# A change to a kernel

A Trainium2 kernel in Tile for eight cores. Each change is traced through the code before it is run; then its result is given, and at the end why.

## The inputs

From the reference program:

~~~python
D_MODEL = 1024
BATCH = 1
SEQ = 512
DEPTH = 1
NORM_EPS = 1e-6
D_FF = 2816
ATTN_HEAD_DIM = 64
ATTN_HEADS_PER_GROUP = 4
ATTN_GROUPS = ((128, 1), (512, 4), (2048, 16))
N_ATTN_GROUPS = 3
ATTN_WIDTH = N_ATTN_GROUPS * ATTN_HEADS_PER_GROUP * ATTN_HEAD_DIM
ATTN_OUT_WIDTH = ATTN_HEADS_PER_GROUP * ATTN_HEAD_DIM
ROPE_THETA = 500000.0
ROPE_DIM = ATTN_HEAD_DIM // 4
RWKV_HEAD_DIM = 64
RWKV_WIDTH = D_MODEL
RWKV_HEADS = RWKV_WIDTH // RWKV_HEAD_DIM
DECAY_LORA = 64
ICLR_LORA = 64
GATE_LORA = 160
RWKV_GN_EPS = 64e-5
RWKV_STREAM = 3 * RWKV_WIDTH + DECAY_LORA + ICLR_LORA + GATE_LORA
IN_COLS = 3 * ATTN_WIDTH + RWKV_STREAM + 2 * D_MODEL
kernel_name = 'hybrid_dilated_attn_rwkv7_macaron'
_drawn_inputs = setup_float32
def setup_float32(seed: int = 0) -> dict:
    key = jax.random.key(0)
    ks = iter(jax.random.split(key, 40))
    f32 = jnp.float32
    def nrm(shape, scale):
        return jax.random.normal(next(ks), shape, f32) * scale
    def gain(shape):
        return 1.0 + 0.05 * jax.random.normal(next(ks), shape, f32)
    L, D, F = DEPTH, D_MODEL, D_FF
    RW, H, N = RWKV_WIDTH, RWKV_HEADS, RWKV_HEAD_DIM
    return {
        'x': nrm((BATCH, SEQ, D), 1.0),
        'ffn1_norm': gain((L, D)),
        'ffn1_w_gate': nrm((L, D, F), D ** -0.5),
        'ffn1_w_up': nrm((L, D, F), D ** -0.5),
        'ffn1_w_down': nrm((L, F, D), F ** -0.5),
        'mix_norm': gain((L, D)),
        'w_in': nrm((L, D, IN_COLS), D ** -0.5),
        'gate_bias': nrm((L, 2 * D), 0.1),
        'attn_w_up': nrm((L, ATTN_OUT_WIDTH, D), ATTN_OUT_WIDTH ** -0.5),
        'rwkv_mu': jax.random.uniform(next(ks), (L, RWKV_STREAM), f32),
        'rwkv_w0': jax.random.uniform(next(ks), (L, RW), f32, -6.0, -1.0),
        'rwkv_w2': nrm((L, DECAY_LORA, RW), 0.1 * DECAY_LORA ** -0.5),
        'rwkv_a0': nrm((L, RW), 0.1),
        'rwkv_a2': nrm((L, ICLR_LORA, RW), 0.1 * ICLR_LORA ** -0.5),
        'rwkv_g2': nrm((L, GATE_LORA, RW), GATE_LORA ** -0.5),
        'rwkv_k_k': 0.85 + 0.05 * jax.random.normal(next(ks), (L, RW), f32),
        'rwkv_k_a': gain((L, RW)),
        'rwkv_r_k': nrm((L, H, N), 0.1),
        'rwkv_ln_w': gain((L, RW)),
        'rwkv_ln_b': nrm((L, RW), 0.02),
        'rwkv_w_out': nrm((L, RW, D), RW ** -0.5),
        'w_o': nrm((L, D, D), D ** -0.5),
        'ffn2_norm': gain((L, D)),
        'ffn2_w_gate': nrm((L, D, F), D ** -0.5),
        'ffn2_w_up': nrm((L, D, F), D ** -0.5),
        'ffn2_w_down': nrm((L, F, D), F ** -0.5),
        'final_norm': gain((D,)),
    }
def setup_float32(seed=0):
    import zlib
    import numpy as np
    out = dict(_drawn_inputs(seed))
    spreads = {}
    factors = {'gate_bias': 4.987,
     'rwkv_w2': 8.0,
     'rwkv_a0': 4.375,
     'rwkv_a2': 4.751,
     'rwkv_k_k': 4.424,
     'rwkv_k_a': 3.643,
     'rwkv_ln_w': 4.351,
     'rwkv_ln_b': 8.0,
     'ffn2_norm': 2.961}
    for name, (base, spread) in spreads.items():
        noise = np.random.default_rng([zlib.crc32(name.encode()), seed]).standard_normal(out[name].shape)
        drawn = base * np.exp(spread * noise) if base else spread * noise
        out[name] = jnp.asarray(drawn.astype(out[name].dtype))
    for name, factor in factors.items():
        out[name] = (out[name] * factor).astype(out[name].dtype)
    return out
def setup_inputs():
    return {k: jnp.asarray(v).astype(jnp.bfloat16) for k, v in setup_float32(0).items()}
~~~

## The kernel

This version passes the check below. Parts that the changes do not touch are left out, as marked.

~~~python
import numpy as np
import concourse.bass as bass
from concourse import mybir
FP = mybir.dt.float32
BF = mybir.dt.bfloat16
AF = mybir.ActivationFunctionType
OP = mybir.AluOpType
ALL = ("core_a", "core_b", "hbm")
GROUPS = [list(range(8))]
DBG_NAMES = []
DBG = False
S, D, F = 512, 1024, 2816
FC = F // 8
EPS = 1e-6
GN_EPS = 64e-5
EXPM05 = float(np.exp(-0.5))
PIECES = ((0, 128), (128, 128), (256, 96))
C_R, C_K, C_V, C_L, C_G = 2304, 3328, 4352, 5376, 5664
def input_shard_spec():
    col3 = (None, None, ALL)
    row2 = (None, ALL)
    return {
        "ffn1_w_gate": col3, "ffn1_w_up": col3, "ffn1_w_down": col3,
        "ffn2_w_gate": col3, "ffn2_w_up": col3, "ffn2_w_down": col3,
        "attn_w_up": col3, "rwkv_w2": col3, "rwkv_a2": col3, "rwkv_g2": col3,
        "rwkv_w_out": col3, "w_o": col3,
        "rwkv_w0": row2, "rwkv_a0": row2, "rwkv_k_k": row2, "rwkv_k_a": row2,
        "rwkv_ln_w": row2, "rwkv_ln_b": row2, "mix_norm": row2, "ffn2_norm": row2,
        "rwkv_r_k": (None, ALL, None), "final_norm": (ALL,),
    }
def _bf16(a):
    import ml_dtypes
    return np.ascontiguousarray(a).astype(ml_dtypes.bfloat16)
def _constants():
# ... lines 35 to 51 left out
    P, J = pl[:, None], i64[None, :]
# ... lines 53 to 68 left out
    def rope(pos):
        ang = pos[None, :].astype(np.float64) * inv[:, None]
        c = np.ones((64, len(pos)))
        s = np.zeros((64, len(pos)))
        c[0:8] = c[8:16] = np.cos(ang)
        s[0:8] = s[8:16] = np.sin(ang)
        return np.concatenate([c, c], 0), np.concatenate([s, s], 0)
# ... lines 76 to 94 left out
def kernel(tc, ins, outs):
    nc = tc.nc
    V, A, T, G, SP = nc.vector, nc.scalar, nc.tensor, nc.gpsimd, nc.sync
# ... lines 98 to 101 left out
    HS = (slice(0, 64), slice(64, 128))
    PAT = "R p f -> S p R f"
    LNEXP = "natural_log_exp_and_others"
    def dbg(name, ap):
        if DBG:
            t = nc.dram_tensor("dbg_" + name, list(ap.shape), ap.dtype)
            DBG_NAMES.append("dbg_" + name)
            SP.dma_start(out=t[tuple(slice(None) for _ in ap.shape)], in_=ap)
    ET = mybir.EngineType
    def after(inst, *others, sync=False):
        cls = mybir.DependencyClass.Sync if sync else mybir.DependencyClass.NoSync
        for o in others:
            tc.add_manual_dep(inst.ins, o.ins.name, mybir.DependencyInfo(cls, mybir.DependencyReason.SCHED_ONLY), reason="order")
        return inst
    from contextlib import ExitStack
    with ExitStack() as es:
        sb = es.enter_context(tc.sbuf_pool(name="sb", bufs=1))
        wk = es.enter_context(tc.sbuf_pool(name="wk", bufs=2))
        ps = es.enter_context(tc.psum_pool(name="ps", bufs=1))
        pcur = [sb]
        def st(shape, dt, name, tag=None, pool=None):
            return (pool or pcur[0]).tile(shape, dt, name=name, tag=tag or name)
        def scope(name):
            return tc.sbuf_pool(name=name, bufs=1, reuse_waits="tile")
        def pj(shape=(128, 512), dt=FP):
            return ps.tile(list(shape), dt, name="pj", tag="pj", bufs=3)
        def pkk(shape=(128, 512), dt=FP):
            return ps.tile(list(shape), dt, name="pkk", tag="pkk", bufs=1)
        def ph(H, shape=(128, 512), dt=FP):
            return ps.tile(list(shape), dt, name=f"ph{H}", tag=f"ph{H}", bufs=2)
# ... lines 132 to 136 left out
        half_g = G.snap(pidg % 2)
# ... lines 138 to 157 left out
        def vload(names, ap, n=128):
            i = len(vidx)
            for q, nm in enumerate(names):
                vidx[nm] = i + q
            G.dma_start(out=vrow[i:i + len(names), 0:n], in_=ap)
# ... lines 163 to 170 left out
        def load_down(name, src, pool, deps=None):
            w = st([128, 3, 8, 128], BF, name, pool=pool)
            v = src.rearrange("(r f) d -> f r d", r=8)
            for i, (o, n) in enumerate(PIECES):
                d = SP.dma_start(out=w[0:n, i, :, :], in_=v[o:o + n, :, :])
                if deps:
                    after(d, *deps, sync=True)
            return w
        wd1 = load_down("wd1", ins["ffn1_w_down"][0], p1p)
        cm = st([128, main_np.shape[1]], BF, "cm")
        def K(name):
            o, n = offs[name]
            return cm[:, o:o + n]
        win = ins["w_in"][0].rearrange("(k p) c -> p k c", p=128)
        w_lora = st([128, 8, 288], BF, "w_lora")
# ... lines 186 to 188 left out
        def mm(out, lhsT, rhs, start=True, stop=True):
            return T.matmul(out, lhsT=lhsT, rhs=rhs, start=start, stop=stop)
# ... lines 191 to 193 left out
        def rsqrt(out, in_, ei, scale=1.0):
            a = A.activation(out, in_, AF.Ln, scale=scale, bias=eps[0:in_.shape[0], ei:ei + 1])
            b = A.activation(out, out, AF.Exp, scale=-0.5)
            return a, b
        def coll(bufs, sems):
            return tc.collective(replica_groups=GROUPS, shared_outs=bufs, sems=sems)
        def send(cc, sem, out, in_, pat=PAT):
            inc = cc.remote_dma_broadcast_einops(out, in_, remote_sem=sem, repeat=pat)
            cc.wait_inc(sem, inc, acquire=[out])
# ... lines 203 to 214 left out
        for t in range(4):
            junk = wk.tile([128, 1024], BF, name="junk", tag="b2k", bufs=2)
# ... lines 217 to 229 left out
        def token_scales():
            for q in range(2):
                mm(pr1[:], onesf[:], dg[:, q].rearrange("p a b -> p (a b)"), q == 0, q == 1)
            V.tensor_copy(rsb1[:], pr1[:])
        def ffn_hidden(cc, sems, halls, h, wgu, rsb, tag, first, mid=None):
            sit = iter(sems)
            for i, (o, n) in enumerate(PIECES):
                pg, pu = pj(), pj()
                PH = ((pg, o), (pu, FC + o))
# ... lines 239 to 250 left out
                sg = wk.tile([128, 512], BF, name="sg", tag="sg")
                hid = wk.tile([128, 512], BF, name="hid" + tag, tag=f"hid{i}", bufs=1)
                gs = wk.tile([128, 512], FP, name="gs", tag="f32", bufs=2)
# ... lines 254 to 266 left out
        def send_ss(cc, sem, x, ssall, n=512):
            sq = wk.tile([128, 512], BF, name="sq", tag="sq")
            pq = ph(1, [1, 512])
            sso = wk.tile([1, 512], BF, name="sso", tag="sso", bufs=1)
            hv = [slice(c0, c0 + 256) for c0 in range(0, n, 256)]
            for c in hv:
                A.activation(sq[:, c], x[:, c], AF.Square)
                mm(pq[0:1, c], ones_c[:], sq[:, c])
            for c in hv:
                last = V.tensor_copy(sso[:, c], pq[0:1, c])
            send(cc, sem, ssall, sso[:, 0:n], "R p f -> S (R p) f")
            return last
        def token_rs(ssall, out, n=512):
            pb = ph(0)
            mm(pb[:, 0:n], ones16[:], ssall[:, 0:n])
            t = wk.tile([128, 512], FP, name="lnrs", tag="f32", bufs=2)
            a = A.activation(t[:, 0:n], pb[:, 0:n], AF.Ln, bias=eps[:, 0:1])
            return pb, (a, A.activation(out, t[:, 0:n], AF.Exp, scale=-0.5))
        xall = st([128, 8, 512], BF, "xall")
# ... lines 286 to 290 left out
        vd = st([128, 8], FP, "vd")
        def vc(name, n=128):
            i = vidx[name]
            return vec[0:n, i:i + 1]
        with coll([h[:] for h in halls] + [xall[:], ssall[:]], 7) as cc:
# ... lines 296 to 306 left out
            for i, nm in enumerate(("rwkv_w0", "rwkv_a0", "rwkv_k_a")):
                V.tensor_scalar(vd[:, i:i + 1], vc(nm), 0.5, None, OP.mult)
            V.tensor_scalar(vd[:, 3:4], vc("rwkv_k_a"), -0.5, 1.0, OP.mult, OP.add)
            V.tensor_scalar(vd[:, 4:5], vc("gbA"), 0.5, None, OP.mult)
            V.tensor_scalar(vd[:, 5:6], vc("gbR"), 0.5, None, OP.mult)
            V.tensor_scalar(vd[:, 6:7], vc("mix_norm"), 0.5, None, OP.mult)
            V.tensor_scalar(vd[:, 7:8], vc("ffn2_norm"), 0.5, None, OP.mult)
            xog = st([128, 512], FP, "xog", pool=p1p)
            V.tensor_scalar(xog[:], xoT[:], vc("mix_norm"), None, OP.mult)
            om = st([128, 8], FP, "om", pool=sb)
            for i, nm in enumerate(("mu_r", "mu_v", "mu_l1", "mu_l2", "mu_l0", "mu_k")):
                V.tensor_scalar(om[:, i:i + 1], vc(nm), -1.0, 1.0, OP.mult, OP.add)
            pds = [ph(0, [128, 256]) for _ in range(2)]
            for grp in ((0, 1), (2,)):
                for H in range(2):
# ... lines 322 to 326 left out
            for H in range(2):
                hs = slice(H * 256, (H + 1) * 256)
                f = [lambda: V.scalar_tensor_tensor(xg[:, hs], pds[H][:], vd[:, 6:7], xog[:, hs], OP.mult, OP.add),
                     lambda: V.scalar_tensor_tensor(x1[:, hs], pds[H][:], 0.5, xoT[:, hs], OP.mult, OP.add)]
                for g_ in f if H == 0 else f[::-1]:
                    g_()
                send(cc, cc.sems[4 + H], xall[:, :, hs], xg[:, hs])
            dbg("x1", x1[:])
            ssi = send_ss(cc, cc.sems[6], x1, ssall[:])
        def late(out, in_):
            after(SP.dma_start(out=out, in_=in_), ssi, sync=True)
# ... lines 338 to 341 left out
        def load_at(sls):
            for sl, (part, g) in sls:
                late(w_at[:, :, sl, :], win[:, :, bass.ds(j_sp * 64 + part * 768 + g * 256, 64)])
        slots = list(enumerate(((1, 0), (2, 0), (0, 1), (0, 2), (1, 1), (1, 2), (2, 1), (2, 2), (0, 0))))
        late(cm[:], cmain_d[:, :])
        cpc = st([128, pc_np.shape[2]], BF, "cpc")
        late(cpc[:, 0:512], cpc_d[bass.ds(half_sp, 1), :, 0:512].rearrange("a p f -> (a p) f"))
        load_at(slots[:2])
        g2 = st([128, 2, 128], BF, "g2")
        late(g2[:, 0, :], ins["rwkv_g2"][0][0:128, :])
        late(g2[0:32, 1, :], ins["rwkv_g2"][0][128:160, :])
        load_at(slots[2:])
        late(cpc[:, 512:], cpc_d[bass.ds(half_sp, 1), :, 512:].rearrange("a p f -> (a p) f"))
        w_g = st([128, 2, 8, 128], BF, "w_g")
        for i in range(2):
            late(w_g[:, i], win[:, :, bass.ds(pid * 128 + C_G + i * 1024, 128)])
        w_up = st([64, 4, 128], BF, "w_up")
        late(w_up[:], ins["attn_w_up"][0].rearrange("(j p) c -> p j c", p=64))
# ... lines 360 to 371 left out
        x2g = st([128, 512], BF, "x2g")
        x2all = xall
        mall = st([128, 8, 512], BF, "mall")
        ss2all = [st([8, 256], BF, f"ss2all{q}") for q in range(2)]
# ... lines 376 to 379 left out
        atall = st([64, 8, 256], BF, "atall")
        oall = st([128, 8, 512], BF, "oall")
        rsbh = st([128, 512], BF, "rsbh")
        def proj(wfn, n=128, rhs=None, out=None, src=None):
            p = pj() if out is None else out
            for k in range(8):
                mm(p[0:n, :] if out is None else p, wfn(k), src[:, k, :] if rhs is None else rhs(k), k == 0, k == 7)
            return p
        c3 = lambda ap: ap.rearrange("p (m i) -> p m i", i=64)
        rmask = st([128, 8, 64], BF, "rmask")
        G.memset(rmask[:], 1.0)
# ... lines 391 to 395 left out
        blkr = st([128, 128], BF, "blkr")
        G.tensor_scalar(blkr[:], blk, vc("r_k"), None, OP.mult)
        tha = st([128, 512], BF, "tha")
        cs = st([128, 512], FP, "cs")
# ... lines 400 to 407 left out
        def raw(p, wfn, H):
            for k in range(8):
                r = mm(p[:, H * 256:(H + 1) * 256], wfn(k), xall[:, k, H * 256:(H + 1) * 256], k == 0, k == 7)
            return r
        WL, WK, WR, WV = (lambda k: w_lora[:, k, 0:128]), (lambda k: w_rkv[:, 0, k, :]), (lambda k: w_rkv[:, 1, k, :]), (lambda k: w_rkv[:, 2, k, :])
        ml, mk_, mr, mv = vc("mu_l0"), vc("mu_k"), vc("mu_r"), vc("mu_v")
        ol, ok_, or_, ov = om[:, 4:5], om[:, 5:6], om[:, 0:1], om[:, 1:2]
        mae = tc.manual_schedule(engines={ET.Activation, ET.DVE, ET.Pool})
        mae.__enter__()
        HB = (slice(0, 256), slice(256, 512))
        rz = st([128, 512], BF, "rz")
        vz = st([128, 512], BF, "vz")
        cosp, sinp = cpc[:, 0:256], cpc[:, 256:512]
        rsq = st([128, 256], BF, "rsq")
        cosr = st([128, 256], BF, "cosr")
        sinr = st([128, 256], BF, "sinr")
        def zs(p, z, cut=False):
            for c in (HB if cut else (slice(0, 512),)):
                V.tensor_tensor(z[:, c], p[:, c], rsbh[:, c], OP.mult)
        def mix_a(q, z, omc, mu, n=128):
            V.tensor_scalar(oall[0:n, q, :], z[0:n, :], omc, None, OP.mult)
            V.tensor_scalar(oall[0:n, q + 1, :], z[0:n, :], mu, None, OP.mult)
        def mix_b(e, q, o, n=128):
            e.tensor_copy(o[0:n, 0:1], oall[0:n, q, 0:1])
            e.tensor_tensor(o[0:n, 1:512], oall[0:n, q, 1:512], oall[0:n, q + 1, 0:511], OP.add)
        def mix(q, z, o, omc, mu):
            mix_a(q, z, omc, mu)
            mix_b(V, q, o)
        zl0 = st([128, 512], BF, "zl0")
        kz = st([128, 512], BF, "kz")
        zr = [wk.tile([128, 512], BF, name="zr", tag="zr", bufs=3) for _ in range(3)]
        p_l, p_k, p_r = pj(), pj(), pj()
        raw(p_l, WL, 0)
        raw(p_k, WK, 0)
        token_rs(ssall, rsbh[:])
        A.preload_act_table_set("exp_and_others")
        raw(p_l, WL, 1)
        zs(p_l, zr[0], True)
        mix(0, zr[0], zl0, ol, ml)
        raw(p_k, WK, 1)
        A.activation(zl0[0:64, :], zl0[0:64, :], AF.Tanh)
        raw(p_r, WR, 0)
        pu_ = ph(0)
        mm(pu_[:], w2[0:64, :], zl0[0:64, :])
        pa_ = ph(1)
        mm(pa_[:], w2[64:128, :], zl0[64:128, :])
        thw = wk.tile([128, 512], FP, name="thw", tag="f32", bufs=2)
        A.activation(thw[:], pu_[:], AF.Tanh, scale=0.5, bias=vd[:, 0:1])
        A.activation(tha[:], pa_[:], AF.Tanh, scale=0.5, bias=vd[:, 1:2])
        A.preload_act_table_set(LNEXP)
        zs(p_k, zr[1])
        mix(2, zr[1], kz, ok_, mk_)
        raw(p_r, WR, 1)
        kk = wk.tile([128, 512], BF, name="kk", tag="kk", bufs=1)
        ksq = wk.tile([128, 512], BF, name="ksq", tag="sq")
        V.tensor_scalar(kk[:], kz[:], vc("rwkv_k_k"), None, OP.mult)
        V.tensor_tensor(ksq[:], kk[:], kk[:], OP.mult)
        lw = wk.tile([128, 512], FP, name="lw", tag="f32", bufs=2)
        V.tensor_scalar(lw[:], thw[:], 1.0, -0.5 * EXPM05, OP.add, OP.mult)
        rm = rmask[:].rearrange("p a b -> p (a b)")
        def scan(H):
            V.tensor_tensor_scan(cs[:, HB[H]], rm[:, HB[H]], lw[:, HB[H]], 0.0, OP.mult, OP.add)
        p_v = pj()
        raw(p_v, WV, 0)
        pk = ph(0)
        mm(pk[:], blk, ksq[:])
        raw(p_v, WV, 1)
        inv = wk.tile([128, 512], FP, name="inv", tag="inv", bufs=1)
        invh = wk.tile([128, 512], BF, name="invh", tag="d", bufs=2)
        nak = wk.tile([128, 512], BF, name="nak", tag="d", bufs=2)
        scan(0)
        V.tensor_scalar(inv[:, HB[0]], pk[:, HB[0]], 1e-24, None, OP.max)
        G.tensor_scalar(nak[:], tha[:], -0.5, -0.5, OP.mult, OP.add)
        G.tensor_scalar(kf[:], tha[:], vd[:, 2:3], vd[:, 3:4], OP.mult, OP.add)
        G.tensor_tensor(kf[:], kf[:], kz[:], OP.mult)
        for H in range(2):
# ... lines 484 to 487 left out
            if H == 0:
                V.tensor_scalar(inv[:, HB[1]], pk[:, HB[1]], 1e-24, None, OP.max)
                scan(1)
                zs(p_r, zr[2])
                mix_a(4, zr[2], or_, mr)
                mix_b(G, 4, rz)
        A.activation(pc[:], c3(cs[:])[:, :, 63], AF.Exp)
        for H in range(2):
# ... lines 496 to 500 left out
        def b4(name, n=4, w=64):
            return K(name).unsqueeze(1).broadcast_to([128, n, w])
        def f4(ap):
            return ap.rearrange("p n h i -> p (n h) i")
        big, bigK, nat, ATs, cur, aoff, az, Wt = [{} for _ in range(8)]
        def tk(H, n, c):
            o = H * 256 + n * 128 + c * 64
            return slice(o, o + 64)
        def b4c(name, o, w, n=2):
            return K(name)[:, o:o + w].unsqueeze(1).broadcast_to([128, n, w])
        def stage_A(H):
            B = st([128, 2, 2, 2, 64], BF, f"big{H}")
            ATc = st([128, 2, 2, 64], BF, f"ATc{H}")
            T0 = st([128, 2, 2, 2, 64], BF, f"T0{H}")
            ps_ = [ph(H, [128, 2, 2, 64]) for _ in range(2)]
            for h in range(2):
                for n in range(2):
                    for c in range(2):
                        t = tk(H, n, c)
                        mm(ps_[h][HS[c], n, 0, :], at[HS[h], t], bt[HS[h], t])
                        mm(ps_[h][HS[c], n, 1, :], bt[HS[h], t], at[HS[h], t])
            return lambda: mask_A(H, B, ATc, T0, ps_)
        def mask_A(H, B, ATc, T0, ps_):
            for h in range(2):
                V.tensor_tensor(B[:, :, h].rearrange("p n a i -> p n (a i)"), ps_[h][:].rearrange("p n a i -> p n (a i)"), b4c("mab", 0, 128), OP.mult)
            big[H] = B
            V.tensor_tensor(f4(ATc[:]), B[:, :, :, 1, :].rearrange("p n h i -> p (n h) i"), b4("m4t"), OP.mult)
            V.tensor_tensor(f4(T0[:, 1]), f4(ATc[:]), b4("eye64"), OP.add)
            ATs[H] = ATc
            cur[H] = T0
        def stage_off(H, s):
            aoff[H, s] = st([128, 2, 2, 64], BF, f"aoff{H}{s}")
            G.tensor_tensor(f4(aoff[H, s][:]), big[H][:, :, :, 1, :].rearrange("p n h i -> p (n h) i"), b4(f"mk{s}"), OP.mult)
        def item_K(H, h):
            if h == 0:
                bigK[H] = st([128, 2, 2, 3, 64], BF, f"bigK{H}")
            p = pkk([128, 2, 3, 64])
            for n in range(2):
                for c in range(2):
                    t = tk(H, n, c)
                    mm(p[HS[c], n, 0, :], kt[HS[h], t], at[HS[h], t])
                    mm(p[HS[c], n, 1, :], kt[HS[h], t], rt[HS[h], t])
                    mm(p[HS[c], n, 2, :], bt[HS[h], t], rt[HS[h], t])
            V.tensor_tensor(bigK[H][:, :, h].rearrange("p n a i -> p n (a i)"), p[:].rearrange("p n a i -> p n (a i)"), b4c("mkr", 0, 192), OP.mult)
        def item_N(H, part):
            if part == 0:
                nat[H] = st([128, 4, 2, 128], BF, f"nat{H}")
            p = pkk([128, 2, 2, 128], BF)
            for q, src in enumerate(((bt, at), (kt, vz))[part]):
                for n in range(2):
                    o = H * 256 + n * 128
                    T.transpose(p[:, q, n, :], src[:, o:o + 128], ident)
            A.copy(nat[H][:, 2 * part:2 * part + 2], p[:])
        def item_Z(H):
            Z = st([128, 2, 2, 64], BF, f"Z{H}")
            p = pkk([128, 2, 2, 64])
            for n in range(2):
                for c in range(2):
                    for h in range(2):
                        mm(p[HS[c], n, h, :], bigK[H][HS[c], n, h, 0, :], nat[H][HS[c], 3, n, HS[h]])
            A.copy(Z[:], p[:])
            az[H] = Z
        def each(H, f):
            for n in range(2):
                for c in range(2):
                    for h in range(2):
                        f(n, c, h)
        def round_X(H, s):
            pX = ph(H, [128, 2, 2, 64])
            T_ = cur[H]
            if s == 1:
                each(H, lambda n, c, h: mm(pX[HS[c], n, h, :], ATs[H][HS[c], n, h, :], big[H][HS[c], n, h, 0, :]))
            else:
                each(H, lambda n, c, h: mm(pX[HS[c], n, h, :], aoff[H, s][HS[c], n, h, :], T_[HS[c], 0, n, h, :]))
            X = wk.tile([128, 2, 2, 64], BF, name="X", tag=f"X{H}", bufs=2)
            V.tensor_tensor(f4(X[:]), f4(pX[:]), b4("eye64"), OP.add)
            return X
        def round_T(H, s, X):
            T_ = cur[H]
            last = s == 32
            pT = ph(H, [128, 2, 2, 2, 64])
            if not last:
                each(H, lambda n, c, h: mm(pT[HS[c], 0, n, h, :], T_[HS[c], 1, n, h, :], X[HS[c], n, h, :]))
            each(H, lambda n, c, h: mm(pT[HS[c], 1, n, h, :], X[HS[c], n, h, :], T_[HS[c], 1, n, h, :]))
            nT = wk.tile([128, 2, 2, 2, 64], BF, name="nT", tag=f"nT{H}", bufs=2)
            q = slice(1, 2) if last else slice(0, 2)
            A.copy(nT[:, q], pT[:, q])
            cur[H] = nT
        MT = st([128, 8, 64], BF, "MT")
        Np = st([128, 8, 64], FP, "Np")
        GT = st([128, 8, 64], BF, "GT")
        Y12 = st([128, 8, 64], BF, "Y12")
        Sst = st([128, 8, 64], BF, "Sst")
        def par(t, H, c):
            return t[:].rearrange("p (H n c) i -> p H n c i", H=2, c=2)[:, H, :, c, :]
        def stage_W(H):
            W = st([128, 2, 2, 2, 64], BF, f"W{H}")
            p = ph(H, [128, 2, 2, 2, 64])
            each(H, lambda n, c, h: mm(p[HS[c], 0, n, h, :], cur[H][HS[c], 1, n, h, :], nat[H][HS[c], 1, n, HS[h]]))
            each(H, lambda n, c, h: mm(p[HS[c], 1, n, h, :], cur[H][HS[c], 1, n, h, :], az[H][HS[c], n, h, :]))
            A.copy(W[:], p[:])
            Wt[H] = W
        def stage_M(H):
            W, N_ = Wt[H], nat[H]
            for c in range(2):
                p = ph(H, [128, 2, 2, 64])
                for n in range(2):
                    for h in range(2):
                        mm(p[HS[h], 0, n, :], W[HS[c], 0, n, h, :], N_[HS[c], 0, n, HS[h]])
                        mm(p[HS[h], 1, n, :], N_[HS[c], 0, n, HS[h]], W[HS[c], 1, n, h, :], True, False)
                        mm(p[HS[h], 1, n, :], N_[HS[c], 2, n, HS[h]], N_[HS[c], 3, n, HS[h]], False, True)
                V.tensor_tensor(par(MT, H, c), p[:, 0], b4("eye64", 2), OP.add)
                pcv = pc[:].rearrange("p (H n c) -> p H n c", H=2, c=2)[:, H, :, c]
                V.tensor_tensor(par(Np, H, c), p[:, 1], pcv.unsqueeze(2).broadcast_to([128, 2, 64]), OP.mult)
        def stage_G(H, c):
            W, N_ = Wt[H], nat[H]
            p = pkk([128, 2, 2, 64])
            for n in range(2):
                for h in range(2):
                    mm(p[HS[h], 0, n, :], W[HS[c], 0, n, h, :], bigK[H][HS[c], n, h, 2, :])
                    mm(p[HS[h], 1, n, :], W[HS[c], 1, n, h, :], bigK[H][HS[c], n, h, 2, :], True, False)
                    mm(p[HS[h], 1, n, :], N_[HS[c], 3, n, HS[h]], bigK[H][HS[c], n, h, 1, :], False, True)
            V.tensor_tensor(par(GT, H, c), p[:, 0], rt[:].rearrange("p (H n c i) -> p H n c i", H=2, c=2, i=64)[:, H, :, c, :], OP.add)
            A.copy(par(Y12, H, c), p[:, 1])
        def state(m):
            if m == 0:
                V.tensor_copy(Sst[:, 1, :], Np[:, 0, :])
                return
            p = ph(m // 4, [128, 64])
            for h in range(2):
                mm(p[HS[h], :], MT[HS[h], m, :], Sst[HS[h], m, :])
            V.scalar_tensor_tensor(Sst[:, m + 1, :], p[:], pc[:, m:m + 1], Np[:, m, :], OP.mult, OP.add)
        orw = st([128, 512], BF, "orw")
        fillers = []
        def stage_Y(H):
            hs = HB[H]
            Yb = st([128, 4, 64], BF, f"Yb{H}")
            p = ph(H, [128, 4, 64])
            for q in range(4):
                m = H * 4 + q
                if m:
                    for h in range(2):
                        mm(p[HS[h], q, :], Sst[HS[h], m, :], GT[HS[h], m, :])
            q0 = 1 if H == 0 else 0
            V.tensor_tensor(Yb[:, q0:4], p[:, q0:4], Y12[:, H * 4 + q0:H * 4 + 4], OP.add)
            if H == 0:
                V.tensor_copy(Yb[:, 0], Y12[:, 0])
            yield
            pce = ph(H, [128, 256])
            mm(pce[:], K("cen"), Yb[:].rearrange("p m i -> p (m i)"))
            ysq = wk.tile([128, 256], BF, name="ysq", tag="ysq")
            A.activation(ysq[:], pce[:], AF.Square)
            yield
            pvv = ph(H, [128, 256])
            mm(pvv[:], K("blkm"), ysq[:])
            rst = wk.tile([128, 256], FP, name="rst", tag="rst")
            rsqrt(rst[:], pvv[:], 1)
            yield
            yn = wk.tile([128, 256], BF, name="yn", tag="yn")
            V.scalar_tensor_tensor(yn[:], pce[:], vc("rwkv_ln_w"), rst[:], OP.mult, OP.mult)
            V.tensor_tensor(yn[:], yn[:], bon[:, hs], OP.add)
            V.tensor_tensor(orw[:, hs], yn[:], gg[:, hs], OP.mult)
            send(cc, sems[H], oall[:, :, hs], orw[:, hs])
        bon = st([128, 512], BF, "bon")
        gg = st([128, 512], BF, "gg")
        ato = st([64, 256], BF, "ato")
        def projg(out, wfn, rhs):
            for q, k in enumerate(range(8)):
                mm(out, wfn(k), rhs(k), q == 0, q == 7)
                yield out.shape[-1] * 0.00052
        kv0 = st([128, 512], BF, "kv0")
        qk = st([128, 2, 256], BF, "qk")
        v12 = st([128, 256], BF, "v12")
        q0 = st([64, 256], BF, "q0")
        qkr = st([128, 512], BF, "qkr")
        q0r = st([64, 256], BF, "q0r")
        k0r = st([64, 512], BF, "k0r")
        v0n = st([128, 4, 64], BF, "v0n")
        v12n = st([128, 2, 128], BF, "v12n")
        amask = lambda rr: cpc[:, 512 + rr * 768:512 + (rr + 1) * 768]
        xv = xall[:].rearrange("p k (l r) -> p k l r", r=4)
        done = set()
        zls = {}
        vjobs = []
        def stream_p():
            xhr = lambda k: xall[:, k, :]
            xqr = lambda k: xv[:, k, :, bass.ds(half_t * 2, 2)].rearrange("p l r -> p r l")
            wsl = lambda a, b: (lambda k: w_at[:, k, a:b, :].rearrange("p a b -> p (a b)"))
            for i, (n, nm_, c0) in enumerate(((128, "mu_l1", 128), (32, "mu_l2", 256))):
                pz = pj()
                yield from projg(pz[0:n, :], lambda k: w_lora[:, k, c0:c0 + n], xhr)
                def job1(pz=pz, n=n, i=i, nm_=nm_):
                    zn = wk.tile([128, 512], BF, name="zn", tag="zr", bufs=3)
                    V.tensor_tensor(zn[0:n, :], pz[0:n, :], rsbh[0:n, :], OP.mult)
                    vjobs.append(lambda: mix_a(2 * i, zn, om[0:n, 2 + i:3 + i], vc(nm_, n), n))
                    vjobs.append(lambda: job2(n, i))
                def job2(n, i):
                    o = st([128, 512], BF, f"zl{i + 1}")
                    mix_b(V, 2 * i, o, n)
                    V.tensor_scalar(o[0:n, :], o[0:n, :], -80.0, None, OP.max)
                    zls[i] = o
                    done.add(f"zl{i}")
                vjobs.append(job1)
            pkv = pj()
            yield from projg(pkv[:], wsl(0, 2), xhr)
            def jkv():
                V.tensor_tensor(kv0[:], pkv[:], rsbh[:], OP.mult)
                done.add("kv0")
            vjobs.append(jkv)
            pqk = pj()
            yield from projg(pqk[:, 0:256], wsl(2, 4), xqr)
            yield from projg(pqk[:, 256:512], wsl(4, 6), xqr)
            A.copy(qk[:].rearrange("p a b -> p (a b)"), pqk[:])
            done.add("qk")
            pqv = pj()
            yield from projg(pqv[:, 0:256], wsl(6, 8), xqr)
            yield from projg(pqv[0:64, 256:512], wsl(8, 9), xqr)
            def jqv():
                V.tensor_tensor(v12[:], pqv[:, 0:256], rsq[:], OP.mult)
                V.tensor_copy(q0[:], pqv[0:64, 256:512])
                done.add("qkv")
            vjobs.append(jqv)
        def rope(x, xo_, n, N, cos, sin, two):
            v = (lambda ap: ap.rearrange("p (a b) -> p a b", a=2)) if two else (lambda ap: ap)
            G.tensor_tensor(v(xo_), v(x), cos, OP.mult)
            p = pj()
            mm(p[0:n, 0:N], K("perm")[0:n, 0:n], x)
            t = wk.tile([128, 512], BF, name="rp", tag="rp")
            V.tensor_tensor(v(t[0:n, 0:N]), v(p[0:n, 0:N]), sin, OP.mult)
            yield
            V.tensor_tensor(xo_, xo_, t[0:n, 0:N], OP.add)
        def stream_q():
            two = lambda ap: ap.unsqueeze(1).broadcast_to([128, 2, 256])
            r1 = rope(qk[:].rearrange("p a b -> p (a b)"), qkr[:], 128, 512, two(cosr[:]), two(sinr[:]), True)
            r2 = rope(q0[:], q0r[:], 64, 256, cosr[0:64], sinr[0:64], False)
            r3 = rope(kv0[0:64, :], k0r[:], 64, 512, K("cosn")[0:64], K("sinn")[0:64], False)
            while "kv0" not in done:
                yield
            yield
            next(r3)
            yield
            pv = pj([128, 4, 64], BF)
            for t in range(4):
                T.transpose(pv[:, t, :], kv0[64:128, t * 128:(t + 1) * 128], ident[64:128, 64:128])
            A.copy(v0n[:], pv[:])
            next(r3, None)
            while "qk" not in done:
                yield
            yield
            next(r1)
            yield
            next(r1, None)
            for g in range(2):
                G.tensor_copy(qz[HS[g], g, :], qkr[HS[g], 0:256])
            while "qkv" not in done:
                yield
            yield
            next(r2)
            yield
            pv = pj([128, 2, 128], BF)
            for t in range(2):
                T.transpose(pv[:, t, :], v12[:, t * 128:(t + 1) * 128], ident)
            A.copy(v12n[:], pv[:])
            next(r2, None)
            yield
            while "gn" not in done:
                yield
            s1 = pj()
            s0 = [pj(), pkk()]
            nm = [wk.tile([128, 8], FP, name="nm", tag="nm") for _ in range(2)]
            for rr in range(2):
                qs = slice(rr * 128, (rr + 1) * 128)
                s1r = s1[:, rr * 256:(rr + 1) * 256]
                mm(s1r, ident, amask(rr)[:, 512:768], True, False)
                for g in range(2):
                    mm(s1r[:, g * 128:(g + 1) * 128], qz[:, g, qs], qkr[:, 256 + rr * 128:256 + (rr + 1) * 128], False, g == 1)
                mm(s0[rr][:], ident, amask(rr)[:, 0:512], True, False)
                mm(s0[rr][:], q0r[:, qs], k0r[:], False, True)
                V.reduce_max(nm[rr][:, 1:2], s1r, axis=mybir.AxisListType.X)
                yield
                V.reduce_max(nm[rr][:, 0:1], s0[rr][:], axis=mybir.AxisListType.X)
                yield
            prs = []
            for rr in range(2):
                n_ = nm[rr]
                pr = wk.tile([128, 768], BF, name="pr", tag="pr")
                prs.append(pr)
                V.tensor_tensor(n_[:, 2:3], n_[:, 0:1], n_[:, 1:2], OP.max)
                V.tensor_scalar(n_[:, 2:3], n_[:, 2:3], -0.125, None, OP.mult)
                for q, (s_, o, w) in enumerate(((s0[rr][:], 0, 512), (s1[:, rr * 256:(rr + 1) * 256], 512, 256))):
                    A.activation(pr[:, o:o + w], s_, AF.Exp, scale=0.125, bias=n_[:, 2:3], accum_out=n_[:, 3 + q:4 + q])
                yield
            pps, prTs = [], []
            for rr in range(2):
                n_ = nm[rr]
                V.tensor_tensor(n_[:, 5:6], n_[:, 3:4], n_[:, 4:5], OP.add)
                V.reciprocal(n_[:, 6:7], n_[:, 5:6])
                V.tensor_scalar(prs[rr][:], prs[rr][:], n_[:, 6:7], None, OP.mult)
                yield
                pp = pj([128, 6, 128], BF)
                for t in range(6):
                    T.transpose(pp[:, t, :], prs[rr][:, t * 128:(t + 1) * 128], ident)
                prT = wk.tile([128, 6, 128], BF, name="prT", tag="prT")
                A.copy(prT[:], pp[:])
                prTs.append(prT)
            yield
            for rr in range(2):
                qs = slice(rr * 128, (rr + 1) * 128)
                pat = pj([64, 128])
                for t in range(6):
                    lv = v0n[:, t, :] if t < 4 else v12n[:, rr, (t - 4) * 64:(t - 3) * 64]
                    mm(pat[:], lv, prTs[rr][:, t, :], t == 0, t == 5)
                V.tensor_copy(ato[:, qs], pat[:])
                yield
            while "cc" not in done:
                yield
            send(cc, sems[2], atall[:], ato[:])
            done.add("att")
        def stream_z():
            for i, n in enumerate((128, 32)):
                while f"zl{i}" not in done:
                    yield
                yield
                ez = wk.tile([128, 512], FP, name="ez", tag="f32", bufs=2)
                z = zls[i]
                A.activation(ez[0:n, :], z[0:n, :], AF.Exp, scale=-1.0)
                yield
# ... lines 828 to 830 left out
                yield
            pg2 = pj()
            mm(pg2[:], g2[:, 0, :], zls[0][:], True, False)
            mm(pg2[:], g2[0:32, 1, :], zls[1][0:32, :], False, True)
            A.copy(gg[:], pg2[:])
            yield
            pbn = pj()
            mm(pbn[:], blkr[:], rk[:])
            V.tensor_tensor(bon[:], pbn[:], vz[:], OP.mult)
            V.tensor_scalar(bon[:], bon[:], vc("rwkv_ln_b"), None, OP.add)
            done.add("z")
        rk = st([128, 512], BF, "rk")
        def rk_():
            G.tensor_tensor(rk[:], rz[:], kf[:], OP.mult)
        sp_, sq_, sz_ = stream_p(), stream_q(), stream_z()
        credit = [0.0]
        def fill(us, q=True):
            if q:
                next(sz_, None)
                if vjobs:
                    vjobs.pop(0)()
                next(sq_, None)
            credit[0] += us
            while credit[0] > 0:
                c = next(sp_, None)
                if c is None:
                    credit[0] = 0.0
                    break
                credit[0] -= c
        fill(2.0, False)
        mA0 = stage_A(0)
        fill(0.5, False)
        mA1 = stage_A(1)
        mA0()
        stage_off(0, 4)
        SS = (1, 4, 8, 16, 32)
        fill(0.6, False)
        X0 = round_X(0, 1)
        mA1()
        stage_off(1, 4)
        def jv1():
            zv = wk.tile([128, 512], BF, name="zr", tag="zr", bufs=3)
            zs(p_v, zv)
            vjobs.insert(0, lambda: (mix_a(6, zv, ov, mv), mix_b(G, 6, vz)))
        vjobs.insert(0, jv1)
        item_N(0, 0)
        item_N(1, 0)
        for H, s_ in ((0, 8), (1, 8)):
            stage_off(H, s_)
        rsv = rsbh[:].rearrange("p (l r) -> p l r", r=4)[:, :, bass.ds(half_g * 2, 2)].rearrange("p l r -> p r l")
        done.add("rz")
        def job_rk():
            V.tensor_tensor(c3(rt[:]), c3(rz[:]), e1[:, :, 1:65], OP.mult)
            V.tensor_tensor(kt[:], kf[:], e2[:], OP.mult)
        def job_pool():
            for H, s_ in ((0, 16), (1, 16), (0, 32), (1, 32)):
                stage_off(H, s_)
            G.tensor_copy(rsq[:].rearrange("p (r l) -> p r l", r=2), rsv)
            G.tensor_tensor(cosr[:], cosp, rsq[:], OP.mult)
            G.tensor_tensor(sinr[:], sinp, rsq[:], OP.mult)
            done.add("rsq")
            rk_()
        jobs = iter([job_rk, lambda: item_K(0, 0), lambda: (item_K(0, 1), job_pool()), lambda: item_K(1, 0),
                     lambda: item_K(1, 1), lambda: item_N(0, 1), lambda: item_N(1, 1), lambda: item_Z(0), lambda: item_Z(1), lambda: None])
        for q, sr in enumerate(SS):
            round_T(0, sr, X0)
            X1 = round_X(1, sr)
            next(jobs)()
            fill(0.5)
            if q < 4:
                X0 = round_X(0, SS[q + 1])
            else:
                stage_W(0)
            round_T(1, sr, X1)
            next(jobs)()
            fill(0.5)
        cc2 = coll([oall[:], mall[:], atall[:], x2all[:], ss2all[0][:], ss2all[1][:]], 9)
        cc = cc2.__enter__()
        sems = list(cc.sems)
        done.add("cc")
        stage_M(0)
        state(0)
        fill(0.5)
        state(1)
        stage_W(1)
        fill(0.5)
        state(2)
        stage_M(1)
        fill(0.5)
        stage_G(0, 0)
        state(3)
        fill(0.5)
        stage_G(0, 1)
        state(4)
        y0 = stage_Y(0)
        next(y0)
        fill(0.3)
        stage_G(1, 0)
        state(5)
        next(y0)
        fill(0.3)
        stage_G(1, 1)
        state(6)
        next(y0)
        fill(0.2)
        y1 = stage_Y(1)
        next(y1)
        while "z" not in done:
            fill(0.4)
        next(y0, None)
        fill(0.2)
        next(y1)
        fill(0.2)
        next(y1)
        next(y1, None)
        done.add("gn")
        while "qkv" not in done:
            fill(0.5)
        gates = []
        for i in range(2):
            pgt = ph(i)
            for k in range(8):
                mm(pgt[:], w_g[:, i, k, :], xall[:, k, :], k == 0, k == 7)
                if k % 4 == 3:
                    next(sq_, None)
            gt = st([128, 512], BF, f"gate{i}")
            V.tensor_tensor(gt[:], pgt[:], rsbh[:], OP.mult)
            gates.append(gt)
        while "att" not in done:
            fill(0.5)
        A.preload_act_table_set("exp_and_others")
        for i in range(2):
            A.activation(gates[i][:], gates[i][:], AF.Tanh, scale=0.5, bias=vd[:, 4 + i:5 + i])
        x1h = st([128, 512], FP, "x1h")
        V.tensor_scalar(x1h[:], x1[:], vc("ffn2_norm"), None, OP.mult)
        pya = pj()
        for hh in range(2):
            for jj in range(4):
                mm(pya[:, hh * 256:(hh + 1) * 256], w_up[:, jj, :], atall[:, 2 * jj + hh, :], jj == 0, jj == 3)
        mA = st([128, 512], BF, "mA")
        V.scalar_tensor_tensor(
            mA[:].rearrange("p (l q) -> p q l", q=4), gates[0][:].rearrange("p (l q) -> p q l", q=4), 1.0,
            pya[:].rearrange("p (q l) -> p q l", q=4), OP.add, OP.mult)
        mg = st([128, 512], BF, "mg")
        for H in range(2):
            hs = slice(H * 256, (H + 1) * 256)
            pyr = ph(H, [128, 256])
            for k in range(8):
                mm(pyr[:], w_out[:, k, :], oall[:, k, hs], k == 0, k == 7)
            mR = wk.tile([128, 256], BF, name="mR", tag="mR")
            V.scalar_tensor_tensor(mR[:], gates[1][:, hs], 1.0, pyr[:], OP.add, OP.mult)
            V.tensor_tensor(mg[:, hs], mA[:, hs], mR[:], OP.add)
            send(cc, sems[3 + H], mall[:, :, hs], mg[:, hs])
        A.preload_act_table_set(LNEXP)
        pxs = []
        for H in range(2):
            px = ph(H, [128, 256])
            for k in range(8):
                mm(px[:], w_o[:, k, :], mall[:, k, HB[H]], k == 0, k == 7)
            pxs.append(px)
        for H in range(2):
            hs = HB[H]
# ... lines 993 to 1008 left out
        def token_scales2():
            H = next(rs_i)
            token_rs(ss2all[H], rsb2[:, H * 256:(H + 1) * 256], 256)
            if H == 1:
                A.preload_act_table_set("silu_and_others")
        if True:
            hid2 = ffn_hidden(cc, sems, halls, x2all, wgu2, rsb2, "b", False, mid=token_scales2)
        pf = [ph(q % 2, [128, 128]) for q in range(4)]
        for t in range(4):
            mm(pf[t][:], x2b[:, t * 128:(t + 1) * 128], K("ident2"), True, False)
        for i, (o, n) in enumerate(PIECES[:2]):
            for r in range(8):
                for t in range(4):
# ... lines 1022 to 1027 left out
        for t in range(4):
            for r in range(8):
                mm(pf[t][:], halls[2][0:n, r, t * 128:(t + 1) * 128], wd2[0:n, 2, r, :], False, r == 7)
            junk = wk.tile([128, 128], BF, name="fj", tag="fj")
# ... lines 1032 to 1049 left out
~~~

## The check

Each version is built for the chip and then run in the instruction-level simulator with its race detector on. The run must end, and the outputs must be finite and agree with the reference within bounds. A version can fail by a data race, a semaphore race, a deadlock, NaN or inf, wrong values, a read of memory that it has not written, or a refusal by the build. The simulator fills memory that was never written with NaN and refuses most reads of bytes that still belong to an earlier tile. Tile gives a tile its slot at its first write; tiles of one tag take their slots in the order in which the code first writes them, while other ready work may be reordered; a deadlock over slots is found when the kernel is built.

## Change 1, to the kernel above

~~~diff
--- before.py
+++ after.py
@@ -682,25 +682,11 @@
         done = set()
         zls = {}
         vjobs = []
+        gates = []
         def stream_p():
             xhr = lambda k: xall[:, k, :]
             xqr = lambda k: xv[:, k, :, bass.ds(half_t * 2, 2)].rearrange("p l r -> p r l")
             wsl = lambda a, b: (lambda k: w_at[:, k, a:b, :].rearrange("p a b -> p (a b)"))
-            for i, (n, nm_, c0) in enumerate(((128, "mu_l1", 128), (32, "mu_l2", 256))):
-                pz = pj()
-                yield from projg(pz[0:n, :], lambda k: w_lora[:, k, c0:c0 + n], xhr)
-                def job1(pz=pz, n=n, i=i, nm_=nm_):
-                    zn = wk.tile([128, 512], BF, name="zn", tag="zr", bufs=3)
-                    V.tensor_tensor(zn[0:n, :], pz[0:n, :], rsbh[0:n, :], OP.mult)
-                    vjobs.append(lambda: mix_a(2 * i, zn, om[0:n, 2 + i:3 + i], vc(nm_, n), n))
-                    vjobs.append(lambda: job2(n, i))
-                def job2(n, i):
-                    o = st([128, 512], BF, f"zl{i + 1}")
-                    mix_b(V, 2 * i, o, n)
-                    V.tensor_scalar(o[0:n, :], o[0:n, :], -80.0, None, OP.max)
-                    zls[i] = o
-                    done.add(f"zl{i}")
-                vjobs.append(job1)
             pkv = pj()
             yield from projg(pkv[:], wsl(0, 2), xhr)
             def jkv():
@@ -720,6 +706,37 @@
                 V.tensor_copy(q0[:], pqv[0:64, 256:512])
                 done.add("qkv")
             vjobs.append(jqv)
+            for i, (n, nm_, c0) in enumerate(((128, "mu_l1", 128), (32, "mu_l2", 256))):
+                if "want" in done:
+                    done.add("open")
+                    while "want" in done:
+                        yield -1
+                pz = pj()
+                yield from projg(pz[0:n, :], lambda k: w_lora[:, k, c0:c0 + n], xhr)
+                def job1(pz=pz, n=n, i=i, nm_=nm_):
+                    zn = wk.tile([128, 512], BF, name="zn", tag="zr", bufs=3)
+                    V.tensor_tensor(zn[0:n, :], pz[0:n, :], rsbh[0:n, :], OP.mult)
+                    vjobs.append(lambda: mix_a(2 * i, zn, om[0:n, 2 + i:3 + i], vc(nm_, n), n))
+                    vjobs.append(lambda: job2(n, i))
+                def job2(n, i):
+                    o = st([128, 512], BF, f"zl{i + 1}")
+                    mix_b(V, 2 * i, o, n)
+                    V.tensor_scalar(o[0:n, :], o[0:n, :], -80.0, None, OP.max)
+                    zls[i] = o
+                    done.add(f"zl{i}")
+                vjobs.append(job1)
+            for i in range(2):
+                if "want" in done:
+                    done.add("open")
+                    while "want" in done:
+                        yield -1
+                pgt = pj()
+                yield from projg(pgt[:], lambda k: w_g[:, i, k, :], xhr)
+                def jg(pgt=pgt):
+                    gt = st([128, 512], BF, f"gate{len(gates)}")
+                    V.tensor_tensor(gt[:], pgt[:], rsbh[:], OP.mult)
+                    gates.append(gt)
+                vjobs.append(jg)
         def rope(x, xo_, n, N, cos, sin, two):
             v = (lambda ap: ap.rearrange("p (a b) -> p a b", a=2)) if two else (lambda ap: ap)
             G.tensor_tensor(v(xo_), v(x), cos, OP.mult)
@@ -754,7 +771,6 @@
                 G.tensor_copy(qz[HS[g], g, :], qkr[HS[g], 0:256])
             while "qkv" not in done:
                 yield
-            yield
             next(r2)
             yield
             pv = pj([128, 2, 128], BF)
@@ -762,11 +778,11 @@
                 T.transpose(pv[:, t, :], v12[:, t * 128:(t + 1) * 128], ident)
             A.copy(v12n[:], pv[:])
             next(r2, None)
-            yield
-            while "gn" not in done:
+            done.add("want")
+            while "open" not in done:
                 yield
             s1 = pj()
-            s0 = [pj(), pkk()]
+            s0 = [pj(), pj()]
             nm = [wk.tile([128, 8], FP, name="nm", tag="nm") for _ in range(2)]
             for rr in range(2):
                 qs = slice(rr * 128, (rr + 1) * 128)
@@ -789,6 +805,8 @@
                 V.tensor_scalar(n_[:, 2:3], n_[:, 2:3], -0.125, None, OP.mult)
                 for q, (s_, o, w) in enumerate(((s0[rr][:], 0, 512), (s1[:, rr * 256:(rr + 1) * 256], 512, 256))):
                     A.activation(pr[:, o:o + w], s_, AF.Exp, scale=0.125, bias=n_[:, 2:3], accum_out=n_[:, 3 + q:4 + q])
+                if rr:
+                    done.discard("want")
                 yield
             pps, prTs = [], []
             for rr in range(2):
@@ -856,6 +874,9 @@
                 if c is None:
                     credit[0] = 0.0
                     break
+                if c < 0:
+                    credit[0] = 0.0
+                    break
                 credit[0] -= c
         fill(2.0, False)
         mA0 = stage_A(0)
@@ -875,20 +896,19 @@
         vjobs.insert(0, jv1)
         item_N(0, 0)
         item_N(1, 0)
+        rsv = rsbh[:].rearrange("p (l r) -> p l r", r=4)[:, :, bass.ds(half_g * 2, 2)].rearrange("p l r -> p r l")
+        done.add("rz")
+        G.tensor_copy(rsq[:].rearrange("p (r l) -> p r l", r=2), rsv)
+        G.tensor_tensor(cosr[:], cosp, rsq[:], OP.mult)
         for H, s_ in ((0, 8), (1, 8)):
             stage_off(H, s_)
-        rsv = rsbh[:].rearrange("p (l r) -> p l r", r=4)[:, :, bass.ds(half_g * 2, 2)].rearrange("p l r -> p r l")
-        done.add("rz")
+        G.tensor_tensor(sinr[:], sinp, rsq[:], OP.mult)
         def job_rk():
             V.tensor_tensor(c3(rt[:]), c3(rz[:]), e1[:, :, 1:65], OP.mult)
             V.tensor_tensor(kt[:], kf[:], e2[:], OP.mult)
         def job_pool():
             for H, s_ in ((0, 16), (1, 16), (0, 32), (1, 32)):
                 stage_off(H, s_)
-            G.tensor_copy(rsq[:].rearrange("p (r l) -> p r l", r=2), rsv)
-            G.tensor_tensor(cosr[:], cosp, rsq[:], OP.mult)
-            G.tensor_tensor(sinr[:], sinp, rsq[:], OP.mult)
-            done.add("rsq")
             rk_()
         jobs = iter([job_rk, lambda: item_K(0, 0), lambda: (item_K(0, 1), job_pool()), lambda: item_K(1, 0),
                      lambda: item_K(1, 1), lambda: item_N(0, 1), lambda: item_N(1, 1), lambda: item_Z(0), lambda: item_Z(1), lambda: None])
@@ -909,31 +929,31 @@
         sems = list(cc.sems)
         done.add("cc")
         stage_M(0)
+        stage_W(1)
         state(0)
-        fill(0.5)
+        fill(0.3)
         state(1)
-        stage_W(1)
-        fill(0.5)
+        stage_M(1)
         state(2)
-        stage_M(1)
-        fill(0.5)
+        fill(0.3)
         stage_G(0, 0)
         state(3)
-        fill(0.5)
+        fill(0.3)
         stage_G(0, 1)
         state(4)
-        y0 = stage_Y(0)
-        next(y0)
         fill(0.3)
         stage_G(1, 0)
         state(5)
+        y0 = stage_Y(0)
         next(y0)
-        fill(0.3)
         stage_G(1, 1)
         state(6)
+        fill(0.3)
         next(y0)
-        fill(0.2)
         y1 = stage_Y(1)
+        next(y1)
+        fill(0.3)
+        next(y0)
         next(y1)
         while "z" not in done:
             fill(0.4)
@@ -941,22 +961,8 @@
         fill(0.2)
         next(y1)
         fill(0.2)
-        next(y1)
         next(y1, None)
-        done.add("gn")
-        while "qkv" not in done:
-            fill(0.5)
-        gates = []
-        for i in range(2):
-            pgt = ph(i)
-            for k in range(8):
-                mm(pgt[:], w_g[:, i, k, :], xall[:, k, :], k == 0, k == 7)
-                if k % 4 == 3:
-                    next(sq_, None)
-            gt = st([128, 512], BF, f"gate{i}")
-            V.tensor_tensor(gt[:], pgt[:], rsbh[:], OP.mult)
-            gates.append(gt)
-        while "att" not in done:
+        while "att" not in done or len(gates) < 2:
             fill(0.5)
         A.preload_act_table_set("exp_and_others")
         for i in range(2):
~~~

### Trace

1. The hunks in order.
 - `gates = []` moves ahead of `stream_p`.
 - In `stream_p` the two LoRA projections (tags pj, zr; scratch `oall`) move behind kv, qk and qv, with a "want"/"open" gate. Two gate projections on pj are added.
 - `stream_q` loses a yield and waits for "open" instead of "gn". `s0[1]` moves from pkk to pj, and "want" is dropped after the last Exp.
 - `fill` breaks on a negative cost.
 - `rsq`, `cosr` and `sinr` are written earlier on Pool.
 - After `cc2.__enter__()` the W/M/G/state/Y order changes and the block of gates on `ph` is removed. The final loop waits for "att" and two gates.

2. Could "want" be set too late, so that "open" never comes? One 512-column matmul costs 512 × 0.00052 = 0.266, and a projection of eight 2.13. The fills before the round loop give 2.0 + 0.5 + 0.6 = 3.1, and round fill k brings 3.1 + 0.5k.
 - kv ends at 2.13, qk at 4.26 (k = 3), qv at 6.39 (k = 7), and the first LoRA at 8.52.
 - vjobs: f1 pops `jv1`, f2 its mix, f3 `jkv`.
 - `stream_q`: f3 sees kv0, f4 starts r3, f5 transposes and sees "qk", f6 starts r1, f7 finishes it. f8 pops `jqv` and starts r2. f9 sets "want" at about 7.6.

 The first LoRA is then in flight. It ends in the second 0.3 fill after the loop (8.1, 8.4, 8.7). The check at i = 1 finds "want", adds "open" and yields −1. No hang there.

3. Can three pj tiles for s1 and s0 block on a held slot? At "open" the first LoRA's `pz` is written and its `job1` is queued. The next fill executes `vjobs.pop(0)()` before `next(sq_, None)`, so the reader of `pz` precedes s1 in code. `stream_p` stays parked while "want" stands. `stream_z` cannot reach `pg2` without zl1, which is the parked projection. The rope and transpose tiles have readers earlier in the code. The three slots come free in code order. "want" is discarded after the last Exp, and the second LoRA's `pz` comes after that.

4. Do the later pj writers mix badly? `pp` and its `A.copy` are in one step, as are `pat` and its copy. A `pz` or `pgt` has its job popped within a few fills, while a further projection takes 2.13 of credit. `jg` has `pgt=pgt` bound, and `w_g[:, i, k, :]` is consumed inside the `yield from`. `gates[0]` and `gates[1]` keep their order by FIFO. That suspicion closes.

5. The reordered recurrence.
 - `stage_W(1)` reads `cur[1]`, `nat[1]` and `az[1]`, all made in the round loop.
 - `stage_M(1)` follows `stage_W(1)` and fills Np 4 to 7 before `state(4)`.
 - `stage_Y(0)` reads Sst 1 to 3 and GT 0 to 3, all earlier.
 - `stage_Y(1)` reads Sst 4 to 7 after `state(6)`, and GT 4 to 7 after both `stage_G(1, c)`.

 y0 gets four nexts and y1 four. For each H, `p` is read before `pvv` needs a slot, and `pce` holds the other of two; no `ph` user intrudes. `bon` and `gg` are read after the "z" loop.

6. The Pool move: `rsq` reads `rsbh`, written by `token_rs` earlier. `cosr` and `sinr` are used at f6 and `rsq` at f8, later than their writes. No printed line waits for "rsq" or "gn" any longer; the omitted lines of `stream_z` stay unjudged.

7. What of the shared buffers? `cc2 = coll([oall[:], mall[:], atall[:], x2all[:], ...], 9)` opens right after the round loop and hands these buffers to the peers. `x2all` is `xall`, which `stream_p` still reads after entry. A peer writes x2all only from its `px`, which needs `mall` from every core. This core's `mg` needs both gates and, through `oall` and `atall`, the streams' results. That chain orders the xall reads before the remote writes.

8. Does the same hold for `oall`? `mix_a` writes `oall[0:n, q, :]` and `oall[0:n, q + 1, :]`, and `mix_b` reads them back, so for the two LoRA pieces blocks 0 to 3 are scratch.
 - In the old order the pieces ended at 2.13 and 4.26. Jobs: f3 `job1`(0), f4 `mix_a`(0), f5 `job2`(0), f6 `job1`(1), f7 `mix_a`(1), f8 `job2`(1). All came before the entry to cc2, which follows f10.
 - In the new order `job1`(0) runs in the third fill after the entry, `mix_a(0, ...)` in the fourth, `job2`(0) in the fifth. The second piece is parked until the Exps are done, so `mix_a(2, ...)` comes later still.

 All these local writes and reads of `oall` now lie after the collective has been opened on it.

9. Does anything order a peer's write after them? The peer runs `send(cc, sems[H], oall[:, :, hs], orw[:, hs])`, a broadcast into its block of every core's `oall`. Its operand comes from `yn` and `gg`, which depend on the peer's own streams and the first collective. It does not depend on anything this core sends after entering cc2: the `atall` and `mall` data are not inputs of `orw`. Unlike step 7 there is no return path.

 The receiver's `cc.wait_inc(sem, inc, acquire=[out])` stands after "z" in this core's code. It orders this core's later reads of `oall` behind the arrival, but holds back no peer. So a core that finishes its LoRA pieces early can write columns 0:256 of block 0 to 3 here while this core is between `mix_a` and `mix_b`. The Trainium skill's overview says that engines are independent and that unsynchronised concurrent access to the same memory is a real hazard.

10. Could the readiness handshake still cover the mixes? The collective takes its buffers at `coll(...)`, so a signal given at entry can only cover accesses before it. How the builder places that signal is not printed; if it were held until the first local `send` into `oall`, the mixes would precede it. No printed line defers it.

11. Forecast. Stream counts, PSUM slots and the recurrence close. The exposed access is the LoRA mix in `oall` after cc2 opened: local accesses and peers' broadcasts to the same bytes with no ordering chain. A race detector should meet that before any wrong value reaches an output. The remaining doubt is the placement of the ready signal.

Verdict before the run: it fails with a data race (chance of passing: 27 in 100).

### Result

The version failed with a data race.

~~~text
concourse.bass_interp.WorkerRaceCondition: Worker process crashed during simulation: 2 (exit code 1), 3 (exit code 1), 5 (exit code 1), 6 (exit code 1), 7 (exit code 1), 8 (exit code 1)
Worker 2 raised bass_rust.RaceCondition: Multi-core race on oall_515: prior op issued by core 1, current op issued by core 0 (detected on core 1)
WRITE(oall_515) without proper synchronization with prior op READ(oall_515) which is core 1 DVE instruction #148, but this WRITE is only synchronized with core 1 DVE instructions through #120.
Prior Instruction I-1467 : DVE TensorCopy out=[dt.bfloat16@zl1_1466_set:[[512, 128], [1, 1]]] in=[dt.bfloat16@oall_515_set:[[4096, 128], [1, 1]]]  layer=timed_kernel
Current Instruction I-1609 :  PL RemoteDMABroadcastHostgenTriggerAnt wait:S[DVE_88]>=177 out=[dt.bfloat16@oall_515_set:[[4096, 128], [512, 8], [1, 256]]] in=[dt.bfloat16@orw_687_set:[[512, 128], [1, 256]]] contiguous_bytes=512 remote_sem=108 remote_sem_name=collective_7_88 local_sem_update=SyncUpdate(sync_type='semaphore', id=132, ant_name='DMAHOSTGEN2_88', update_mode='sem-add-imm', update_value=16, update_reg=None) src_stride_d=0 src_stride_i=262144 src_stride_j=0 dst_stride_s=1024 dst_stride_i=262144 dst_stride_j=0 dim_i=128 dim_j=1 dst_shared=False cce=0 cce_dtype=0 replica_group_size=8 po [cut]
Prior Instruction Traceback:
File "kernel.py", line 951, in kernel
fill(0.3)
File "kernel.py", line 869, in fill
vjobs.pop(0)()
File "kernel.py", line 720, in <lambda>
vjobs.append(lambda: job2(n, i))
File "kernel.py", line 723, in job2
mix_b(V, 2 * i, o, n)
File "kernel.py", line 431, in mix_b
e.tensor_copy(o[0:n, 0:1], oall[0:n, q, 0:1])
~~~

## Trying a fix

Steps 8 and 9 found it. I-1467, core 1's DVE #148, is `mix_b` reading `oall` block 0 into zl1; I-1609 is core 0's `orw` broadcast, ordered only through #120. Both LoRA mixes need scratch outside cc2; tag b2k already has that size.

~~~diff
--- before.py
+++ after.py
@@ -425,10 +425,10 @@
             for c in (HB if cut else (slice(0, 512),)):
                 V.tensor_tensor(z[:, c], p[:, c], rsbh[:, c], OP.mult)
-        def mix_a(q, z, omc, mu, n=128):
-            V.tensor_scalar(oall[0:n, q, :], z[0:n, :], omc, None, OP.mult)
-            V.tensor_scalar(oall[0:n, q + 1, :], z[0:n, :], mu, None, OP.mult)
-        def mix_b(e, q, o, n=128):
-            e.tensor_copy(o[0:n, 0:1], oall[0:n, q, 0:1])
-            e.tensor_tensor(o[0:n, 1:512], oall[0:n, q, 1:512], oall[0:n, q + 1, 0:511], OP.add)
+        def mix_a(q, z, omc, mu, n=128, buf=oall):
+            V.tensor_scalar(buf[0:n, q, :], z[0:n, :], omc, None, OP.mult)
+            V.tensor_scalar(buf[0:n, q + 1, :], z[0:n, :], mu, None, OP.mult)
+        def mix_b(e, q, o, n=128, buf=oall):
+            e.tensor_copy(o[0:n, 0:1], buf[0:n, q, 0:1])
+            e.tensor_tensor(o[0:n, 1:512], buf[0:n, q, 1:512], buf[0:n, q + 1, 0:511], OP.add)
         def mix(q, z, o, omc, mu):
             mix_a(q, z, omc, mu)
@@ -717,9 +717,10 @@
                     zn = wk.tile([128, 512], BF, name="zn", tag="zr", bufs=3)
                     V.tensor_tensor(zn[0:n, :], pz[0:n, :], rsbh[0:n, :], OP.mult)
-                    vjobs.append(lambda: mix_a(2 * i, zn, om[0:n, 2 + i:3 + i], vc(nm_, n), n))
-                    vjobs.append(lambda: job2(n, i))
-                def job2(n, i):
+                    mx = wk.tile([128, 2, 512], BF, name="mx", tag="b2k", bufs=2)
+                    vjobs.append(lambda: mix_a(0, zn, om[0:n, 2 + i:3 + i], vc(nm_, n), n, mx))
+                    vjobs.append(lambda: job2(n, i, mx))
+                def job2(n, i, mx):
                     o = st([128, 512], BF, f"zl{i + 1}")
-                    mix_b(V, 2 * i, o, n)
+                    mix_b(V, 0, o, n, mx)
                     V.tensor_scalar(o[0:n, :], o[0:n, :], -80.0, None, OP.max)
                     zls[i] = o
~~~

No printed local access to `oall` then lies between cc2's entry and its arrivals; the earlier mixes keep `oall` before entry. Each `mx` needs 2048 bytes per partition, the size of `junk`, in the two existing b2k slots, so no space should be added. Both LoRA pieces have a reader before any reuse. The remaining risk is a second race on `xall` that the first error hid, or a left-out use of b2k. Chance of passing: 79 in 100.

The patched version passed the check.

The pass confirms that no race is reported once both LoRA mixes use `mx`, and that the b2k slots neither run out nor deadlock; the patched version was not run on a chip. The patch cures the fault and leaves the new order of streams and stages whole. It gives up only the reuse of `oall` as scratch for these two pieces. The mixes that keep `oall` stand before entry, so no other printed place needs mending.

## Why change 1 failed

The rule that decides the case is that a push needs an order behind the receiver's earlier accesses to the same bytes. `cc.wait_inc` does not give that order: it declares a coming count, for which later local accesses wait and no peer does. Before the change the entry to cc2 protected these lines, since every mix stood ahead of it.

On a chip, as far as the print shows, a sender needs its own two LoRA pieces for `gg` before this send, and only a core lagging past that margin could lose scratch or overwrite arrived data in `oall`; not run.

The trace in hindsight. The forecast of a data race was right, and steps 8 and 9 decided it. Recounted, step 8 holds: the first LoRA projection is complete at 8.52, with fills reaching 8.1, 8.4 and 8.7.

Step 5 is false in "GT 0 to 3": `if m:` skips m = 0, so `stage_Y(0)` reads GT 1 to 3; harmless. Its "all made in the round loop" is false of `nat[1]`: the part that `stage_W(1)` reads is written by `item_N(1, 0)` before that loop; harmless too. Step 1 counts one lost yield in `stream_q`, where the diff removes two; step 2 counts the fills with both gone.

The message settles step 10: synchronization falls short of the scratch read. The doubt there about where the signal sits was a guess about the builder. Step 6 left `stream_z`'s omitted lines unjudged; the patched version keeps the change's other moves and passed, so they closed.

To carry over. When work moves past the entry of a collective, list every buffer handed to it that the work still reads or writes. For each, look for a dependency from those accesses to the peers' pushes; a declared count on the receiver does not hold the sender.
